# A change to a kernel

A Trainium2 kernel in Tile. Each change is traced through the code before it is run; then its result is given, and at the end why.

## The inputs

From the reference program:

~~~python
D_MODEL = 1024
BATCH = 1
SEQ = 2048
DEPTH = 1
DEC_BATCH = 1
DEC_SEQ = 32
PAST_LEN = 256
CHUNK = 64
MIX_WIDTH = D_MODEL
SB_WIDTH = MIX_WIDTH // 2
SB_HEAD_DIM = 64
N_SB_HEADS = SB_WIDTH // SB_HEAD_DIM
POOL_WIDTH = MIX_WIDTH - SB_WIDTH
POOL_WINDOWS = (2, 4, 8, 16)
N_POOL_GROUPS = len(POOL_WINDOWS)
POOL_GROUP_DIM = POOL_WIDTH // N_POOL_GROUPS
POOL_HIST = 15
D_FF = ((8 * D_MODEL // 3 + 255) // 256) * 256
PLE_DIM = 256
Q_BLOCK = 128
EPS = 1e-6
kernel_name = 'stickbreak_pool_hybrid_stream_step'
_first_inputs = setup_inputs
_narrow_inputs = setup_inputs
~~~

The reference program's inputs, by name, type and shape:

~~~text
x_prompt: float32 [1, 2048, 1024]
x_sample: float32 [1, 32, 1024]
cache_k: float32 [1, 1, 8, 256, 64]
cache_v: float32 [1, 1, 8, 256, 64]
state_pool: float32 [1, 1, 15, 512]
p_prompt: float32 [1, 1, 2048, 256]
p_sample: float32 [1, 1, 32, 256]
g_mix: float32 [1, 1024]
w_in: float32 [1, 1024, 2048]
g_sb_out: float32 [1, 512]
w_pool: float32 [1, 4, 128, 128]
pool_scale: float32 [1, 512]
w_out: float32 [1, 1024, 1024]
g_ffn: float32 [1, 1024]
w_ffn_gate: float32 [1, 1024, 2816]
w_ffn_up: float32 [1, 1024, 2816]
w_ffn_down: float32 [1, 2816, 1024]
g_ple: float32 [1, 1024]
w_ple: float32 [1, 256, 1024]
w_ple_gate: float32 [1, 1024, 1024]
g_final: float32 [1024]
~~~

## The kernel

This version passes the check below. Parts that the changes do not touch are left out, as marked.

~~~python
import collections
from contextlib import ExitStack
import concourse.bass as bass
import concourse.tile as tile
from concourse import mybir
from concourse._compat import with_exitstack
from concourse.masks import make_identity
F32 = mybir.dt.float32
F32R = mybir.dt.float32r
AF = mybir.ActivationFunctionType
ALU = mybir.AluOpType
PSUM = bass.MemoryType.PSUM
DRAM = bass.MemoryType.DRAM
D = 1024
KC = D // 128
SEQ = 2048
DSEQ = 32
PAST = 256
T_ALL = DSEQ + SEQ
NH = 8
HD = 64
SBW = 512
WINS = (2, 4, 8, 16)
HIST = 15
DFF = 2816
NF = DFF // 128
PLE = 256
EPS = 1e-6
G = 4
WB = ((0, 288), (288, 384), (672, 384), (1056, 384), (1440, 384), (1824, 256))
WS = ((0, 1), (2, 3), (4, 5))
WMAX = 384
OB = ((0, 336), (336, 336), (672, 352), (1024, 352), (1376, 352), (1728, 352))
OS = ((0, 1), (2, 3), (4, 5))
OMAX = 352
LAGB, LAGC = 2, 2
NEED = (2, 4, 6)
RAW_BUFS, W_BUFS, LOOK = 3, 3, 1
HX_AHEAD = 2
BETA_BUFS = 7
BG_EVERY = 2
XT_ACT = (1, 3, 5, 7)
HAND_OVER = 3
GPW, SQ_AT = 0, 2
BUBBLE = 8.0
TS_COST = 4.0
LAGE = (1, 3, 6, 6, 6, 6, 6)
PREP_LEAD, PREP_COST = 3, 0.5
ACT_SLOTS, X_SLOTS = 26, 20
RATES = (1.1, 1.2, 0.9, 0.9, 0.9)
def MANUAL(nc):
    return {mybir.EngineType.PE}
def pieces(c0, n):
    out, off = [], 0
    if c0 == 0:
        out.append((0, DSEQ))
        off = DSEQ
    while off < n:
        out.append((off, min(128, n - off)))
        off += 128
    return out
@with_exitstack
# ... lines 63 to 69 left out
):
    nc = tc.nc
    V, S, GP, T = nc.vector, nc.scalar, nc.gpsimd, nc.tensor
    def dma(out, in_, queue=None):
        if out.dtype == F32R:
            out = out.bitcast(F32)
        if in_.dtype == F32R:
            in_ = in_.bitcast(F32)
        (queue or nc.sync).dma_start(out=out, in_=in_)
    const = ctx.enter_context(tc.tile_pool(name="const", bufs=1))
    dram = ctx.enter_context(tc.tile_pool(name="scratch", bufs=1, space=DRAM))
    wpool = ctx.enter_context(tc.tile_pool(name="wpool", bufs=1))
    small = ctx.enter_context(tc.tile_pool(name="small", bufs=4))
    ap = ctx.enter_context(tc.tile_pool(name="att", bufs=1))
    ps_mm = ctx.enter_context(tc.tile_pool(name="ps_mm", bufs=3, space=PSUM))
    ps_x = ctx.enter_context(tc.tile_pool(name="ps_x", bufs=1, space=PSUM))
    ps_z = ctx.enter_context(tc.tile_pool(name="ps_z", bufs=1, space=PSUM))
    ps_tp = ctx.enter_context(tc.tile_pool(name="ps_tp", bufs=2, space=PSUM))
    ps_av = ctx.enter_context(tc.tile_pool(name="ps_av", bufs=1, space=PSUM))
    uid = [0]
    def nm(s):
        uid[0] += 1
        return f"{s}_{uid[0]}"
    phase = {"rest": False, "tail": False, "mm": 0, "tp": 0}
    def av_bank():
        return ps_av.tile([128, 512], F32, tag="av", name=nm("av"))
    def mm_bank():
        phase["mm"] += 1
        if phase["tail"] and phase["mm"] % 6 > 3:
            p, tag = ((ps_z, "z"), (ps_av, "av"))[phase["mm"] % 2]
            return p.tile([128, 512], F32, tag=tag, name=nm("mm"))
        if phase["tail"] and phase["mm"] % 6 == 3 or not phase["tail"] and phase["rest"] and phase["mm"] % 4 == 0:
            return ps_x.tile([128, 512], F32, tag="x", name=nm("mm"))
        return ps_mm.tile([128, 512], F32, tag="mm", name=nm("mm"))
    def tp_bank():
        phase["tp"] += 1
        if not phase["rest"] and phase["tp"] % 3 == 0:
            return ps_x.tile([128, 512], F32, tag="x", name=nm("tp"))
        return ps_tp.tile([128, 512], F32, tag="tp", name=nm("tp"))
    ident = const.tile([128, 128], F32, name="ident")
    make_identity(nc, ident)
    ones = const.tile([128, 1], F32, name="ones")
    GP.memset(ones, 1.0)
    zeros = const.tile([128, 1], F32, name="zeros")
    GP.memset(zeros, 0.0)
    mhalf = const.tile([128, 4], F32, name="mhalf")
    GP.memset(mhalf, -0.5)
    gt = const.tile([128, 32], F32, name="gt")
    goff = {"mix": 0, "ffn": 8, "ple": 16, "sb": 24, "pool": 28}
    def load_gains(keys):
        c0 = goff[keys[0][0]]
        m = sum(src.shape[-1] for _, src in keys) // 128
        gains = const.tile([m, 128], F32, name=nm("gains"))
        for key, src in keys:
            c = goff[key] - c0
            dma(gains[c:c + src.shape[-1] // 128, :], src.rearrange("a (c p) -> (a c) p", p=128))
        def turn():
            bank = tp_bank()
            T.transpose(bank[:, :m], gains, ident[:m, :m])
            S.copy(gt[:, c0:c0 + m], bank[:, :m])
        return turn
    def gcol(key, c):
        return gt[:, goff[key] + c:goff[key] + c + 1]
    recip = const.tile([128, 4, 15], F32, name="recip")
# ... lines 134 to 137 left out
    wp_hi = const.tile([128, 4, 128], F32R, name="wp_hi")
    wp_lo = const.tile([128, 4, 128], F32R, name="wp_lo")
    def split(src, hi, lo):
        S.copy(hi, src)
        V.tensor_sub(lo, src, hi.bitcast(F32))
    wplan = collections.deque()
    wready = collections.deque()
    def wunit():
        while wplan and len(wready) <= LOOK + phase["tail"]:
            plan = wplan.popleft()
            if callable(plan):
                wready.append(plan())
                continue
            src, a, b, eng = plan
            raw = wpool.tile([128, a, b], F32, tag="wraw", name=nm("wraw"), bufs=RAW_BUFS)
            dma(raw, src)
            hi = wpool.tile([128, a, b], F32R, tag="whi", name=nm("whi"), bufs=W_BUFS)
            lo = wpool.tile([128, a, b], F32R, tag="wlo", name=nm("wlo"), bufs=W_BUFS)
            S.copy(hi, raw)
            eng.tensor_sub(lo, raw, hi.bitcast(F32))
            wready.append((hi, lo))
        return wready.popleft()
    def kmaj(src):
        return src.rearrange("(k p) f -> p k f", p=128)
    def plan_col(w, c, eng=V):
        wplan.append((kmaj(w[0, :, c:c + 128]), KC, 128, eng))
    def kpart(w, k, c0=0, c1=128):
        return (w[0][:, k, c0:c1], w[1][:, k, c0:c1])
    def mm3(ps, a, b, first=True, last=True):
        T.matmul(ps, a[0], b[0], start=first, stop=False)
        T.matmul(ps, a[0], b[1], start=False, stop=False)
        T.matmul(ps, a[1], b[0], start=False, stop=last)
    deferred = []
    def defer(n, fn):
        deferred.append([n, fn])
    def tick(all_=False):
        for d in list(deferred):
            d[0] -= 1
            if d[0] <= 0 or all_:
                deferred.remove(d)
                d[1]()
    def flush():
        while deferred:
            tick(True)
    def gemm(ps, terms, first=True, last=True):
        n = len(terms)
        w = ps.shape[-1]
        for i, (a, b) in enumerate(terms):
            mm3(ps, a, b, first and i == 0, last and i == n - 1)
            if i % 2 == 1 and i < n - 1:
                yield 6 * w / 2400.0
        tick()
        yield (2 - n % 2) * 3 * w / 2400.0
    def col_sums(accs, tiles, dim):
        nt = len(tiles)
        ss = small.tile([128, 4], F32, tag="ss", name=nm("ss"))
        bank = tp_bank()
        if any(wd < 128 for _, wd in tiles):
            GP.memset(ss[:, :nt], 1.0)
        for i, (off, wd) in enumerate(tiles):
# ... lines 198 to 208 left out
    def rsqrt_cols(ms, nt):
        r = small.tile([128, 4], F32, tag="r", name=nm("r"))
        GP.tensor_tensor(r[:, :nt], ms[:, :nt], mhalf[:, :nt], op=ALU.pow)
        return r
    def bcast(r, tiles, n, out):
        bank = tp_bank()
        c0 = tiles[0][0]
        for i, (off, wd) in enumerate(tiles):
            T.matmul(bank[:, off - c0:off - c0 + wd], r[:wd, i:i + 1].broadcast_to([wd, 128]), ident[:wd, :wd],
                     start=True, stop=True)
        S.copy(out, bank[:, :n])
    XT = dram.tile([KC, 128, T_ALL], F32, name="xt")
    KS = dram.tile([NH, 128, T_ALL], F32R, name="ks")
    QS = dram.tile([2, 4, 128, T_ALL], F32R, name="qs")
    VS = dram.tile([T_ALL, NH, 128], F32R, name="vs")
    HX = dram.tile([2, KC, 128, T_ALL], F32R, name="hx")
    PEM = dram.tile([2, KC, 128, OMAX], F32, name="pem")
    KSC = dram.tile([NH, 128, PAST], F32R, name="ksc")
    VSC = dram.tile([PAST, NH, 128], F32R, name="vsc")
    def store_k(ks, c, c0, c1, uu):
        for e in range(2):
            dma(ks[2 * c + e, :, c0:c1].rearrange("(a p) n -> p a n", a=2), uu[64 * e:64 * e + 64])
    def rows(c, wd, sample, prompt):
        if c < DSEQ:
            return sample[c:c + wd, :]
        return prompt[c - DSEQ:c - DSEQ + wd, :]
    halo_prev = [None]
    def open_block_pair(sup, xpool, pool):
# ... lines 237 to 239 left out
        def load_x(b):
            for i, (off, wd) in enumerate(st["TL"][b]):
                tag, bufs = ("yt", 2) if b == 1 and i > 0 else ("xn", 4)
                xn = pool.tile([128, D], F32, tag=tag, name=nm("xn"), bufs=bufs)
                dma(xn[:wd, :], rows(st["C0"][b] + off, wd, x_sample[0], x_prompt[0]))
                st["xs"][b].append(xn)
# ... lines 246 to 251 left out
        def prep(b, c):
            n, c0 = st["N"][b], st["C0"][b]
            hh, hl = (xpool.tile([128, WMAX], F32R, tag=t, name=nm(t), bufs=16 + HX_AHEAD)[:, :n] for t in ("hh", "hl"))
            st["hx"][b].append((hh, hl))
            spare = ((ps_av, "av"), (ps_x, "x"), (ps_z, "z"))
            if sup[0] == 0 and c % 5 > 1:
                p, tag = spare[c % 5 - 2]
                bank = p.tile([128, 512], F32, tag=tag, name=nm("prep"))
            else:
                bank = tp_bank()
            for i, (off, wd) in enumerate(st["TL"][b]):
                T.transpose(bank[:, off:off + wd], st["xs"][b][i][:wd, c * 128:(c + 1) * 128], ident[:wd, :wd])
            xt = pool.tile([128, WMAX], F32, tag="xt", name=nm("xt"), bufs=3)[:, :n]
            S.activation(hh, bank[:, :n], AF.Copy, scale=gcol("mix", c))
# ... lines 266 to 277 left out
    def project(sup, pool, st, following):
        N, C0, TL, hx, xs = (st[k] for k in ("N", "C0", "TL", "hx", "xs"))
        r, rbc = {}, {}
        def tmp(b, tag, bufs=2, dt=F32):
            return pool.tile([128, WMAX], dt, tag=tag, name=nm(tag), bufs=bufs)[:, :N[b]]
        def pair(b):
            return st["xpool"].tile([128, 2, WMAX], F32R, tag="uu", name=nm("uu"), bufs=3)[:, :, :N[b]]
        def ahead(b, k):
            while len(hx[b]) <= k:
                st["queue"].popleft()()
        def squares(b):
            ss = small.tile([128, 4], F32, tag="ss", name=nm("ss"))
            if TL[b][0][1] < 128:
                GP.memset(ss, 1.0)
            for i, (off, wd) in enumerate(TL[b]):
                junk = pool.tile([128, D], mybir.dt.bfloat16, tag="kn", name=nm("junk"), bufs=3)
                S.activation(junk[:wd, :], xs[b][i][:wd, :], AF.Square, accum_out=ss[:wd, i:i + 1])
            nt = len(TL[b])
            V.tensor_scalar(ss[:, :nt], ss[:, :nt], 1.0 / D, EPS, op0=ALU.mult, op1=ALU.add)
            r[b] = rsqrt_cols(ss, nt)
        def x_rbc(b):
            rbc[b] = tmp(b, "rbc", 2)
            bcast(r[b], TL[b], N[b], rbc[b])
        def proj_terms(w, b):
            return [(kpart(w, k), hx[b][k]) for k in range(KC)]
# ... lines 303 to 308 left out
        for c in range(8):
            plan_col(w_in, SBW + c * 128 if c < 4 else (c - 4) * 128)
        first = sup[0] == 0
        last = sup[-1] == len(WB) - 1
        L = {b: HIST + N[b] + (HIST if b == 0 else 0) for b in sup}
        segs = {b: [(HIST, 0, DSEQ), (HIST + DSEQ + HIST, DSEQ, N[b] - DSEQ)] if b == 0 else [(HIST, 0, N[b])]
                for b in sup}
        hist_of = {}
        if first:
            sp = pool.tile([HIST, 512], F32, tag="kn", name=nm("sp"), bufs=3)
            dma(sp, state_pool[0, 0])
            spT = pool.tile([128, 4, HIST], F32, tag="halo", name=nm("spT"), bufs=3)
            bank = tp_bank()
            for g in range(4):
                T.transpose(bank[:, 16 * g:16 * g + HIST], sp[:, g * 128:(g + 1) * 128], ident[:HIST, :HIST])
            S.copy(spT, bank[:, :64].rearrange("p (g n) -> p g n", n=16)[:, :, :HIST])
            hist_of[0] = (npool_s[0, 0], DSEQ)
        if last:
            hist_of[sup[-1]] = (npool_p[0, 0], L[sup[-1]] - HIST)
        hist = {b: pool.tile([HIST, 512], F32, tag="kn", name=nm("hist"), bufs=3) for b in hist_of}
        yt = {}
        acc = {b: tmp(b, "acc") for b in sup}
        halo = {}
        def pooled(b, g, ps):
            w = WINS[g]
            up = pool.tile([128, WMAX + 2 * HIST], F32, tag="up", name=nm("up"), bufs=2)[:, :L[b]]
# ... lines 335 to 343 left out
            while sh < w:
                nx = pool.tile([128, WMAX + 2 * HIST], F32, tag="win", name=nm("win"), bufs=2)[:, :L[b]]
                V.tensor_add(nx[:, 2 * sh - 1:], cur[:, 2 * sh - 1:], cur[:, sh - 1:L[b] - sh])
                cur, sh = nx, 2 * sh
            dd = tmp(b, "u", 3)
            for (u0, o0, ln) in segs[b]:
                V.scalar_tensor_tensor(out=dd[:, o0:o0 + ln], in0=cur[:, u0:u0 + ln], scalar=1.0 / w,
# ... lines 351 to 358 left out
            if b in hist_of:
                def tail():
                    bank = tp_bank()
                    h0 = hist_of[b][1]
                    T.transpose(bank[:HIST, :128], up[:, h0:h0 + HIST], ident)
                    S.copy(hist[b][:, g * 128:(g + 1) * 128], bank[:HIST, :128])
                    if g == 3:
                        dma(hist_of[b][0], hist[b])
                defer(1, tail)
            def group_map():
                ps = mm_bank()[:, :N[b]]
                mm3(ps, (wp_hi[:, g, :], wp_lo[:, g, :]), (dh, dl))
                if g == 0:
                    yt[b] = pool.tile([128, 4, WMAX], F32, tag="yt", name=nm("yt"), bufs=2)[:, :, :N[b]]
# ... lines 373 to 375 left out
                else:
                    sq = tmp(b, "sq", 1)
                    S.activation(sq, yt[b][:, g, :], AF.Square)
                    GP.tensor_add(acc[b], acc[b], sq)
# ... lines 380 to 382 left out
        def pool_norm(b):
            rp = col_sums([acc[b]], TL[b], SBW)
            def rest():
                rpb = tmp(b, "sq", 1)
                bcast(rp, TL[b], N[b], rpb)
                def scaled():
                    for g in range(4):
                        u = tmp(b, "u", 3)
                        V.scalar_tensor_tensor(out=u, in0=yt[b][:, g, :], scalar=gcol("pool", g), in1=rpb,
                                               op0=ALU.mult, op1=ALU.mult)
                        uu = pair(b)
                        split(u, uu[:, 0], uu[:, 1])
                        dma(HX[:, 4 + g, :, C0[b]:C0[b] + N[b]].rearrange("a p n -> p a n"), uu)
                defer(1, scaled)
            defer(2, rest)
        halo.update({sup[0] - 1: halo_prev[0]})
        for b in sup:
            halo[b] = pool.tile([128, 4, HIST], F32, tag="halo", name=nm("halo"), bufs=3)
        halo_prev[0] = halo[sup[-1]]
        b0, b1 = sup
        def with_prep(b, ps, w):
            for k in range(KC):
                ahead(b, min(KC - 1, k + PREP_LEAD))
                if k == SQ_AT:
                    squares(b)
                mm3(ps, kpart(w, k), hx[b][k], k == 0, k == KC - 1)
                yield PREP_COST
            tick()
# ... lines 411 to 416 left out
        if first:
            raw = pool.tile([128, 4, 128], F32, tag="kn", name=nm("raw"), bufs=3)
# ... lines 419 to 423 left out
        for i, cost in enumerate(gemm(ps01, proj_terms(w1, b0))):
# ... lines 425 to 446 left out
        def v_out(b, i, half, ps):
            off, wd = TL[b][i]
            v32 = pool.tile([128, 256], F32, tag="u", name=nm("v32"), bufs=3)
            S.activation(v32[:wd, :], ps, AF.Copy, scale=r[b][:wd, i:i + 1])
            vhl = pool.tile([128, 4, 2, HD], F32R, tag="vhl", name=nm("vhl"), bufs=2)
            v4 = v32.rearrange("p (h d) -> p h d", d=HD)
            split(v4[:wd], vhl[:wd, :, 0, :], vhl[:wd, :, 1, :])
            c = C0[b] + off
            dma(VS[c:c + wd, 4 * half:4 * half + 4, :], vhl[:wd].rearrange("p h a d -> p h (a d)"))
            dst, t0 = (nv_s[0, 0], 0) if c == 0 else (nv_p[0, 0], c - DSEQ)
            dma(dst[4 * half:4 * half + 4, t0:t0 + wd, :].rearrange("h t d -> t h d"), v4[:wd], S)
# ... lines 458 to 468 left out
        def k_out(b, c, u):
            tl = TL[b]
            bank = tp_bank()
            kn = pool.tile([128, 4, 2, HD], F32, tag="kn", name=nm("kn"), bufs=3)
# ... lines 473 to 485 left out
        def out_qk(b, c, isk, ps):
            if last and not isk and c >= HAND_OVER:
                u = ap.tile([128, WMAX], F32, tag="bot", name=nm("u"), bufs=3)[:, :N[b]]
                uu = ap.tile([128, 2, WMAX], F32R, tag="aa", name=nm("aa"), bufs=3)[:, :, :N[b]]
# ... lines 490 to 525 left out
    def cache_prep(xpool, pool):
        cks = []
        for t in range(PAST // 128):
            ck = pool.tile([128, NH, HD], F32, tag="xn", name=nm("ck"), bufs=4)
            dma(ck, cache_k[0, 0, :, t * 128:(t + 1) * 128, :].rearrange("h p d -> p h d"))
            cks.append(ck.rearrange("p h d -> p (h d)"))
        for t in range(PAST // 128):
            cv = pool.tile([128, NH, HD], F32, tag="xn", name=nm("cv"), bufs=4)
            dma(cv, cache_v[0, 0, :, t * 128:(t + 1) * 128, :].rearrange("h p d -> p h d"))
            vhl = pool.tile([128, NH, 2, HD], F32R, tag="xn", name=nm("cvhl"), bufs=4)
            split(cv, vhl[:, :, 0, :], vhl[:, :, 1, :])
            dma(VSC[t * 128:(t + 1) * 128], vhl.rearrange("p h a d -> p h (a d)"))
        def keys(c):
            bank = tp_bank()
            for t in range(PAST // 128):
                T.transpose(bank[:, t * 128:(t + 1) * 128], cks[t][:, c * 128:(c + 1) * 128], ident)
            uu = xpool.tile([128, 2, WMAX], F32R, tag="uu", name=nm("uu"), bufs=3)[:, :, :PAST]
            split(bank[:, :PAST], uu[:, 0], uu[:, 1])
            store_k(KSC, c, 0, PAST, uu)
        for c in range(4):
            defer(2 + c, lambda c=c: keys(c))
    def attn_units(gi, qc, qws, segs):
        w = sum(qws)
        qo = [sum(qws[:i]) for i in range(len(qws))]
        attT = ap.tile([128, 4, w], F32, tag="attT", name=nm("attT"), bufs=1)
        def finish_head(h, av):
            hr = slice(64 * (h % 2), 64 * (h % 2) + 64)
            bot = ap.tile([128, w], F32, tag="bot", name=nm("bot"), bufs=3)
            S.copy(bot[hr, :], av[64:128, :w])
            V.tensor_add(attT[hr, h // 2, :], av[0:64, :w], bot[hr, :])
        rel = list(zip(qo, qws))
        box = {}
        def norm0():
            acc = box["acc"] = ap.tile([128, w], F32, tag="bot", name=nm("aacc"), bufs=3)
            S.activation(acc, attT[:, 0, :], AF.Square)
            for c in range(1, 4):
                sq = ap.tile([128, w], F32, tag="bot", name=nm("sq"), bufs=3)
                S.activation(sq, attT[:, c, :], AF.Square)
                GP.tensor_add(acc, acc, sq)
        def norm1():
            box["r"] = col_sums([box["acc"]], rel, SBW)
        def norm2():
            rb = ap.tile([128, w], F32, tag="bot", name=nm("arb"), bufs=3)
            bcast(box["r"], rel, w, rb)
            box["rb"] = rb
        def norm3(c):
            u = ap.tile([128, w], F32, tag="bot", name=nm("u"), bufs=3)
            V.scalar_tensor_tensor(out=u, in0=attT[:, c, :], scalar=gcol("sb", c), in1=box["rb"],
                                   op0=ALU.mult, op1=ALU.mult)
            aa = ap.tile([128, 2, w], F32R, tag="aa", name=nm("aa"), bufs=3)
            split(u, aa[:, 0], aa[:, 1])
            dma(HX[:, c, :, qc:qc + w].rearrange("a p n -> p a n"), aa)
            if c == 3:
                astate["done"] = gi
        for h in range(NH):
            hr = slice(64 * (h % 2), 64 * (h % 2) + 64)
            hd = {"prev": [None] * len(qws)}
            def load_q(h=h, hr=hr, hd=hd):
                t = hd["q"] = ap.tile([128, 2, w], F32R, tag="q", name=nm("q"), bufs=2)
                for half in range(2):
                    dma(t[64 * half:64 * half + 64], QS[:, h // 2, hr, qc:qc + w].rearrange("a p n -> p a n"))
            for si, (ks, vs, kc, kws, diag) in enumerate(segs):
                wk = sum(kws)
                un = {}
                def load(un=un, h=h, hd=hd, ks=ks, vs=vs, kc=kc, kws=kws, wk=wk):
                    if "q" not in hd:
                        load_q(h, slice(64 * (h % 2), 64 * (h % 2) + 64), hd)
                    kt = un["k"] = ap.tile([128, wk], F32R, tag="kt", name=nm("kt"), bufs=3)
                    dma(kt, ks[h, :, kc:kc + wk])
                    vt = un["v"] = ap.tile([128, len(kws), 128], F32R, tag="vt", name=nm("vt"), bufs=3)
                    dma(vt[:kws[0]], vs[kc:kc + wk, h, :].rearrange("(t p) a -> p t a", p=kws[0]))
                    un["b"] = []
                def part_a(i, un=un, hd=hd, kws=kws, wk=wk, diag=diag):
# ... lines 599 to 601 left out
                    z = ps_z.tile([128, 512], F32, tag="z", name=nm("z"))
                    for e in range(2):
                        T.matmul(z[:qw, :wi], hd["q"][:, e, qsl], un["k"][:, :wi], start=(e == 0), stop=(e == 1))
                    beta = ap.tile([128, 384], F32, tag="beta", name=nm("beta"), bufs=BETA_BUFS)
                    keep = ap.tile([128, 385], F32, tag="keep", name=nm("keep"), bufs=5)
# ... lines 607 to 622 left out
                    V.tensor_mul(beta[:qw, :wi], beta[:qw, :wi], keep[:qw, 1:wi + 1])
                    hd["prev"][i] = keep
                    un["b"].append(beta)
                def part_b(j, un=un, kws=kws, diag=diag):
                    k0, kw = sum(kws[:j]), kws[j]
                    i0 = j if diag else 0
                    f0 = qo[i0]
                    bank = tp_bank()
                    for i in range(i0, len(qws)):
                        T.transpose(bank[:kw, qo[i]:qo[i] + qws[i]], un["b"][i][:qws[i], k0:k0 + kw],
                                    ident[:qws[i], :qws[i]])
                    aa = ap.tile([128, 2, w], F32R, tag="aa", name=nm("aa"), bufs=3)
                    ah, al = aa[:, 0], aa[:, 1]
                    split(bank[:kw, f0:w], ah[:kw, f0:w], al[:kw, f0:w])
                    un["a", j] = (ah, al, f0, kw)
                def part_c(j, un=un, hd=hd, h=h, si=si, kws=kws):
                    if si == 0 and j == 0:
                        hd["av"] = av_bank()
                    av = hd["av"]
                    ah, al, f0, kw = un["a", j]
                    end = si == len(segs) - 1 and j == len(kws) - 1
                    T.matmul(av[:, f0:w], un["v"][:kw, j, :], ah[:kw, f0:w], start=(si == 0 and j == 0), stop=False)
                    T.matmul(av[:, f0:w], un["v"][:kw, j, :], al[:kw, f0:w], start=False, stop=end)
                    if end:
                        finish_head(h, av)
                end = si == len(segs) - 1 and h == NH - 1
                m = len(qws)
                cost = m * (m + 1) / 2 if diag else m * len(kws)
                yield (load, [lambda i=i, f=part_a: f(i) for i in range(m)],
                       [(lambda j=j, f=part_b: f(j), lambda j=j, f=part_c: f(j)) for j in range(len(kws))],
                       [norm0, norm1, norm2] + [lambda c=c: norm3(c) for c in range(4)] if end else [], TS_COST if qws[0] < 128 else cost)
    astate = {"done": -1}
    GROUPS = [(0, [DSEQ])] + [(c0 + (DSEQ if c0 == 0 else 0), [128] * ((n if c0 else n - DSEQ) // 128)) for c0, n in WB]
    def all_units():
        prior = []
        for gi, (qc, qws) in enumerate(GROUPS):
            need = (0, 0, 0, 1, 1, 2, 2)[gi]
            if gi == 0:
                segs = [(KS, VS, 0, [DSEQ], True), (KSC, VSC, 0, [128, 128], False)]
            else:
                seg = (KS, VS, qc, qws)
                segs = [seg + (True,)] + [s + (False,) for s in reversed(prior)]
                prior.append(seg)
            for u in attn_units(gi, qc, qws, segs):
                yield (need, gi) + u
    def attention():
        pb, pc, pe = collections.deque(), collections.deque(), collections.deque()
        s = 0
        def late(limit):
# ... lines 672 to 674 left out
            while pb and pb[0][0] <= s and k < limit:
# ... lines 676 to 678 left out
                for e, fe in enumerate(ends):
                    pe.append((s + LAGC + LAGE[e], fe))
                k += 1
            while pe and pe[0][0] <= s:
                pe.popleft()[1]()
        units = all_units()
        nxt = next(units)
        loaded = False
        while nxt is not None:
            need, gi, load, fa, fbc, ends, cost = nxt
            nxt = next(units, None)
            ns = max(len(fa), len(fbc))
            for i in range(ns):
                yield (need, cost / ns)
                if i == 0:
                    if not loaded:
                        load()
                    loaded = False
                if not loaded and nxt is not None and nxt[0] <= att["ready"]:
                    nxt[2]()
                    loaded = True
                if i < len(fa):
                    fa[i]()
# ... lines 702 to 705 left out
            if ends and gi < 2:
                while pb or pc or pe:
                    yield (need, 1.0)
                    late(1)
                    s += 1
        while pb or pc or pe:
            yield (0, 1.0)
            late(1)
            s += 1
    att = {"ready": -1, "gen": attention(), "next": (0, 0.0), "credit": 0.0}
    def step():
        try:
            att["next"] = next(att["gen"])
        except StopIteration:
            att["gen"] = None
# ... lines 721 to 723 left out
    def drive(dense, rate, ready):
        att["ready"] = ready
        for cost in dense:
            att["credit"] += cost * rate
            while att["gen"] is not None and att["credit"] > 0 and att["next"][0] <= ready:
                att["credit"] -= att["next"][1]
# ... lines 730 to 738 left out
    def rest(sup, pool, apool):
        N = {b: OB[b][1] for b in sup}
        C0 = {b: OB[b][0] for b in sup}
        TL = {b: pieces(*OB[b]) for b in sup}
        def tmp(b, tag, bufs=2):
            return pool.tile([128, OMAX], F32, tag=tag, name=nm(tag), bufs=bufs)[:, :N[b]]
        def slot(b):
            return apool.tile([128, 2, OMAX], F32R, tag="as", name=nm("as"), bufs=ACT_SLOTS)[:, :, :N[b]]
        X, h, acc, rbc, mix = {}, {}, {}, {}, {}
        def xslot(b, c):
            x = pool.tile([128, OMAX], F32, tag="xs", name=nm("xs"), bufs=X_SLOTS)[:, :N[b]]
            dma(x, XT[c, :, C0[b]:C0[b] + N[b]])
            return x
        def load_mix(b):
            mix[b] = []
            for c in range(KC):
                p = slot(b)
                dma(p, HX[:, c, :, C0[b]:C0[b] + N[b]].rearrange("a p n -> p a n"))
                mix[b].append((p[:, 0], p[:, 1]))
        def square(b, c, eng=GP):
            if c == 0:
                S.activation(acc[b], X[b][c], AF.Square)
            else:
                sq = tmp(b, "sq", 1)
                S.activation(sq, X[b][c], AF.Square)
                eng.tensor_add(acc[b], acc[b], sq)
        def ready_h(b, c, key):
            p = slot(b)
            hi, lo = p[:, 0], p[:, 1]
            S.activation(hi, X[b][c], AF.Copy, scale=gcol(key, c))
            V.scalar_tensor_tensor(out=lo, in0=X[b][c], scalar=gcol(key, c),
                                   in1=hi.bitcast(F32), op0=ALU.mult, op1=ALU.subtract)
            h[b].append((hi, lo))
            square(b, c)
        def norm1(b):
            rbc[b, "r"] = col_sums([acc[b]], TL[b], D)
        def norm2(b):
            rbc[b] = tmp(b, "rbc", 2)
            bcast(rbc[b, "r"], TL[b], N[b], rbc[b])
        groups = [[0, 1]] + [list(range(f0, f0 + G)) for f0 in range(2, NF, G)]
        def plan_down(fs):
            n = 1024 // len(fs)
            for c in range(0, D, n):
                wplan.append((kmaj(w_down[0, fs[0] * 128:(fs[-1] + 1) * 128, c:c + n]), len(fs), n, V))
        def load_quad(wsrc, f):
            c = f * 128
            w = kmaj(wsrc[0, :, c:c + 256])
            a1 = wpool.tile([128, KC, 128], F32, tag="wraw", name=nm("wraw"), bufs=RAW_BUFS)
            dma(a1, w[:, :, :128])
            r = {"a1": a1, "a11": a1[:, :4], "a12": a1[:, 4:]}
            for key, k in (("a21", 0), ("a22", 4)):
                r[key] = ap.tile([128, 4, 128], F32, tag="aa", name=nm(key), bufs=3)
                dma(r[key], w[:, k:k + 4, 128:])
            return r
        def sums(r):
            for key, tag, bufs, op, x, y in (("s1", "o", 3, GP.tensor_add, "a21", "a22"),
                                             ("s2", "q", 2, GP.tensor_sub, "s1", "a11"),
                                             ("s3", "o", 3, GP.tensor_sub, "a11", "a21"),
                                             ("s4", "q", 2, GP.tensor_sub, "a12", "s2")):
                p = ap if tag == "q" else pool
                r[key] = p.tile([128, 4, 128], F32, tag=tag, name=nm(key), bufs=bufs)
                op(r[key], r[x], r[y])
        UNITS = (("a11", "a12"), ("s1", "s2"), ("s4", "s3"), ("a22",))
        AHEAD = 6
        steps, FIRST = [], {}
        raws = {}
        def plan_quads():
            def emit(j, keys):
# ... lines 807 to 809 left out
                hi = wpool.tile([128, KC, 128], F32R, tag="whi", name=nm("whi"), bufs=W_BUFS)
                lo = wpool.tile([128, KC, 128], F32R, tag="wlo", name=nm("wlo"), bufs=W_BUFS)
# ... lines 812 to 833 left out
        def next_quad():
            if quad["at"] == quad["n"]:
                quad["w"] = wunit()
                quad["at"], quad["n"] = 0, (quad["w"] + (2,))[2]
            i = 4 * quad["at"]
            quad["at"] += 1
            return quad["w"][0][:, i:i + 4], quad["w"][1][:, i:i + 4]
        H = {}
        def home(key, k):
            single = ([("kt", 3, WMAX)] * 3 + [("vt", 3, WMAX)] * 3 + [("beta", BETA_BUFS, 384)] * 7
                      + [("keep", 5, 385)] * 3)
            n = {"t1": k, "t4": 4 + k}.get(key)
            if n is not None:
                return tuple(ap.tile([128, w], F32R, tag=t, name=nm(key), bufs=bufs)[:, :OMAX]
                             for t, bufs, w in single[2 * n:2 * n + 2])
            if key == "t3" and k > 1:
                if k == 2:
                    H["room"] = ap.tile([128, 4, WMAX], F32R, tag="attT", name=nm("t3"), bufs=1)
# ... lines 852 to 855 left out
        def keep_h(key, k, src):
            H[key, k] = home(key, k)
            split(src, *H[key, k])
        def normed(t, b, c):
            V.scalar_tensor_tensor(out=t, in0=X[b][c], scalar=gcol("ffn", c), in1=rbc[b], op0=ALU.mult, op1=ALU.mult)
            return t
        def first_inputs(c):
            if c % 2 == 0:
                H["pair"] = apool.tile([128, 2, OMAX], F32, tag="as", name=nm("hn"), bufs=ACT_SLOTS)
            H["n", c] = normed(H["pair"][:, c % 2, :N[sup[0]]], sup[0], c)
            keep_h("h11" if c < 4 else "h21", c % 4, H["n", c])
        def other_inputs():
            b1 = sup[1]
            def extra():
                return pool.tile([128, OMAX], F32, tag="xs", name=nm("hx"), bufs=X_SLOTS)[:, :N[b1]]
            h12 = {}
            def lower(k):
                h12[k] = normed(tmp(b1, ("acc", "sg")[k // 2]), b1, k)
                t1 = tmp(b1, "t1")
                V.tensor_sub(t1, h12[k], H["n", k])
                keep_h("t1", k, t1)
            def upper(k):
                h22 = normed(extra(), b1, 4 + k)
                t3 = tmp(b1, "t2")
                V.tensor_sub(t3, h22, h12[k])
                t2 = extra()
                V.tensor_add(t2, t3, H["n", k])
                keep_h("t2", k, t2)
                keep_h("h22", k, h22)
                keep_h("t3", k, t3)
                t4 = tmp(b1, "t1")
                GP.tensor_sub(t4, H["n", 4 + k], t2)
                keep_h("t4", k, t4)
            return [lambda f=f, k=k: f(k) for f in (lower, upper) for k in range(4)]
        def h_terms(w, b):
            return [(kpart(w, k), h[b][k]) for k in range(KC)]
        pT = {}
        pns = {}
        def embed_load(b):
            pns[b] = []
            for (off, wd) in TL[b]:
                pn = pool.tile([128, PLE], F32, tag="pn", name=nm("pn"), bufs=4)
                dma(pn[:wd], rows(C0[b] + off, wd, p_sample[0, 0], p_prompt[0, 0]))
                pns[b].append(pn)
        def embed_in(b):
            pT[b] = [(p[:, 0], p[:, 1]) for p in (slot(b), slot(b))]
            for c in range(2):
                bank = tp_bank()
                for i, (off, wd) in enumerate(TL[b]):
                    T.transpose(bank[:, off:off + wd], pns[b][i][:wd, c * 128:(c + 1) * 128], ident[:wd, :wd])
                split(bank[:, :N[b]], *pT[b][c])
            if b == sup[0]:
                embed_load(sup[1])
        def embed_weight(oc):
            raw = pool.tile([128, 2, 128], F32, tag="pw", name=nm("pw"), bufs=2)
            dma(raw, kmaj(w_ple[0, :, oc * 128:(oc + 1) * 128]))
            p = apool.tile([128, 2, 2, 128], F32R, tag="as", name=nm("we"), bufs=ACT_SLOTS)
            split(raw, p[:, 0], p[:, 1])
            return p[:, 0], p[:, 1]
        for b in sup:
# ... lines 916 to 933 left out
        for b in sup:
            X[b], h[b] = {}, []
            acc[b] = tmp(b, "acc", 2)
        for b in sup:
            load_mix(b)
        if tail:
            embed_load(sup[0])
        for b in sup:
            if b == 0:
                yield BUBBLE
            for i, oc in enumerate(range(KC)):
                wu = wunit()
                X[b][oc] = xslot(b, oc)
                ps = mm_bank()[:, :N[b]]
                yield from gemm(ps, [(kpart(wu, k), mix[b][k]) for k in range(KC)])
                V.tensor_add(X[b][oc], X[b][oc], ps)
                if tail:
# ... lines 951 to 965 left out
        def evac_gate(b, pg):
            t1 = tmp(b, "t1")
            V.tensor_mul(t1, pg, rbc[b])
            sg = tmp(b, "sg")
            S.activation(sg, t1, AF.Sigmoid)
            return t1, sg
        def gate_up(f):
            wg = wunit()
            pgs, gv = {}, {}
            out = {}
            b0, b1 = sup
            for b in sup:
                pgs[b] = mm_bank()[:, :N[b]]
                yield from gemm(pgs[b], h_terms(wg, b))
                if f > 0:
                    gv[b] = evac_gate(b, pgs[b])
            if f == 0:
                norm1(b0)
            wu = wunit()
            for b in sup:
                pu = mm_bank()[:, :N[b]]
                yield from gemm(pu, h_terms(wu, b))
                if f == 0:
                    if b == b0:
                        norm1(b1)
                    norm2(b)
                    gv[b] = evac_gate(b, pgs[b])
                t1, sg = gv[b]
                GP.tensor_mul(sg, sg, t1)
                t2 = tmp(b, "t2")
                V.tensor_mul(t2, pu, rbc[b])
                V.tensor_mul(t2, t2, sg)
                p = slot(b)
                hi, lo = p[:, 0], p[:, 1]
                split(t2, hi, lo)
                out[b] = (hi, lo)
            gvals[f] = out
        def down(fs, last):
            ng = len(fs)
            oc_n = 8 // ng
            for u in range(KC // oc_n):
                wd = wunit()
                def terms(j, b, f0=0, f1=ng):
                    return [(kpart(wd, i, j * 128, (j + 1) * 128), gvals[fs[i]][b]) for i in range(f0, f1)]
                opened = {}
                if last and tail and u == 0:
                    for j in range(oc_n):
                        for b in sup:
                            ps = opened[j, b] = mm_bank()[:, :N[b]]
                            yield from gemm(ps, terms(j, b, 0, ng // 2), last=False)
                for j in range(oc_n):
                    oc = u * oc_n + j
                    for b in sup:
                        if opened:
                            ps = opened[j, b]
                            yield from gemm(ps, terms(j, b, ng // 2), first=False)
                        else:
                            ps = mm_bank()[:, :N[b]]
                            yield from gemm(ps, terms(j, b))
                        V.tensor_add(X[b][oc], X[b][oc], ps)
                        if last:
                            ready_h(b, oc, "ple")
        def embedded():
            wes = [embed_weight(0), embed_weight(1)]
            for oc in range(KC):
                if oc + 2 < KC:
                    wes.append(embed_weight(oc + 2))
                we = wes[oc]
                for i, b in enumerate(sup):
                    pe = mm_bank()[:, :N[b]]
                    yield from gemm(pe, [(kpart(we, k), pT[b][k]) for k in range(2)])
                    t = tmp(b, "t2")
                    S.copy(t, pe)
                    dma(PEM[i, oc, :, :N[b]], t)
                if oc == 1:
                    norm1(sup[1])
                if oc == 2:
                    norm2(sup[1])
                    parts.extend(other_inputs())
                for _ in range((0, 0, 2, 2, 1, 0, 1, 0)[oc]):
                    parts.pop(0)()
        parts = []
        def strassen():
            b0, b1 = sup
            n = N[b0]
            sgr = {}
            def prod(ps, inputs):
                w = next_quad()
                yield from gemm(ps, [(kpart(w, k), inputs[k]) for k in range(4)])
            def evac(j, x, b, t):
                src, f = steps[j]
                f += x
                if src is w_gate:
                    tag, p, bufs = ("xs", pool, X_SLOTS) if x or b == b1 or j < AHEAD else ("keep", ap, 5)
                    g = sgr[f, b] = p.tile([128, 385 if p is ap else OMAX], F32, tag=tag, name=nm("g"), bufs=bufs)[:, :n]
                    S.activation(g, t, AF.Silu)
                else:
                    V.tensor_mul(t, t, sgr.pop((f, b)))
                    p = slot(b)
                    split(t, p[:, 0], p[:, 1])
                    gvals.setdefault(f, {})[b] = (p[:, 0], p[:, 1])
            def plus(tag, x, y):
                t = tmp(b0, tag, 2)
                V.tensor_add(t, x, y)
                return t
            p1 = {}
            def front(j):
                pa = mm_bank()[:, :n]
                yield from prod(pa, [H["h11", k] for k in range(4)])
                if 3 <= j < 5:
                    p1[j] = ap.tile([128, 385], F32, tag="keep", name=nm("p1"), bufs=5)[:, :n]
                elif j == 5:
                    p1[j] = tmp(b0, "sq", 1)
                else:
                    p1[j] = ap.tile([128, WMAX], F32, tag="bot", name=nm("p1"), bufs=3)[:, :n]
                S.copy(p1[j], pa)
                pa = mm_bank()[:, :n]
                yield from prod(pa, [H["h21", k] for k in range(4)])
                evac(j, 0, b0, plus("t1", pa, p1[j]))
# ... lines 1085 to 1088 left out
            for j in range(len(steps)):
                if j >= AHEAD:
                    yield from front(j)
                p5 = mm_bank()[:, :n]
                yield from prod(p5, [H["t1", k] for k in range(4)])
                pa = mm_bank()[:, :n]
                yield from prod(pa, [H["t2", k] for k in range(4)])
                u2 = plus("t2", pa, p1.pop(j))
                u4 = plus("acc", p5, u2)
                pa = mm_bank()[:, :n]
                yield from prod(pa, [H["h22", k] for k in range(4)])
                V.tensor_add(u4, pa, u4)
                evac(j, 0, b1, u4)
                pa = mm_bank()[:, :n]
                yield from prod(pa, [H["t3", k] for k in range(4)])
                V.tensor_add(u2, pa, u2)
                evac(j, 1, b1, plus("t1", p5, u2))
                pa = mm_bank()[:, :n]
                yield from prod(pa, [H["t4", k] for k in range(4)])
                V.tensor_add(u2, pa, u2)
                evac(j, 1, b0, u2)
                if FIRST.get(j):
                    yield from down(groups[FIRST[j] - 1], False)
        gvals = {}
        pend = None
        if tail:
            yield from embedded()
            yield from strassen()
        for fs in groups if not tail else ():
            for i, f in enumerate(fs):
                yield from gate_up(f)
                if i == 0 and pend:
                    yield from down(pend, False)
            pend = fs
        pend = groups[-1]
        for b in sup:
            h[b] = []
            acc[b] = tmp(b, "acc", 2)
        if not tail:
            embed_load(sup[0])
        yield from down(pend, True)
        b0, b1 = sup
        def gated(b, oc, we, pg):
            if tail:
                pe = we
            else:
                pe = mm_bank()[:, :N[b]]
                yield from gemm(pe, [(kpart(we, k), pT[b][k]) for k in range(2)])
            if oc == 0:
                if b == b1 and not tail:
                    norm2(b1)
                acc[b] = tmp(b, "acc", 2)
            t1, sg = evac_gate(b, pg)
            t2 = tmp(b, "t2")
            V.tensor_mul(t2, sg, pe)
            V.tensor_add(X[b][oc], X[b][oc], t2)
            if not (tail and b == b1 and oc == KC - 1):
                square(b, oc, V if tail else GP)
        def embed_pair():
            for oc in range(KC):
                wg, we = wunit(), embed_weight(oc)
                pgs = {}
                for b in sup:
                    pgs[b] = mm_bank()[:, :N[b]]
                    yield from gemm(pgs[b], h_terms(wg, b))
                    if oc == 0:
                        norm1(b)
                        if b == b1:
                            norm2(b0)
                        embed_in(b)
                        yield 0.8
                for b in sup:
                    yield from gated(b, oc, we, pgs[b])
        def embed_single(b):
            held = None
            for oc in range(KC):
                wg = wunit()
                pe = apool.tile([128, OMAX], F32, tag="as", name=nm("pe"), bufs=ACT_SLOTS)[:, :N[b]]
                dma(pe, PEM[sup.index(b), oc, :, :N[b]])
                pg = mm_bank()[:, :N[b]]
                yield from gemm(pg, h_terms(wg, b))
                if b == b0 and oc < 2:
                    norm1(sup[oc])
# ... lines 1172 to 1177 left out
                if held is not None:
                    yield from gated(b, oc - 1, *held)
                held = pe, pg
            yield from gated(b, KC - 1, *held)
        left = []
        def back(bank, b, i, oc):
            off, wd = TL[b][i]
            T.transpose(bank[:wd, oc % 4 * 128:(oc % 4 + 1) * 128], X[b][oc][:, off:off + wd], ident)
        def last_left(i):
            if i == 0:
                left.append(gain_row())
            off, wd = TL[b1][i]
            bank = (ps_av, ps_z)[i % 2].tile([128, 512], F32, tag=("av", "z")[i % 2], name=nm("left"))
            for oc in range(4):
                back(bank, b1, i, oc)
            o = apool.tile([128, 512], F32, tag="as", name=nm("o"), bufs=ACT_SLOTS)
            V.tensor_mul(o[:wd], bank[:wd, :], left[0][:wd, :512])
            left.append(o)
        def last_final():
            b = b1
            nt = len(TL[b])
            sq = tmp(b, "sq", 1)
            S.activation(sq, X[b][KC - 1], AF.Square)
            banks = [mm_bank() for _ in range(nt)]
            for oc in range(4, KC - 1):
                for i in range(nt):
                    back(banks[i], b, i, oc)
            r = col_sums([acc[b], sq], TL[b], D)
            for i in range(nt):
                back(banks[i], b, i, KC - 1)
            for i, (off, wd) in enumerate(TL[b]):
                out = rows(C0[b] + off, wd, y_sample[0], y_prompt[0])
                o = left[1 + i]
                S.activation(o[:wd], o[:wd], AF.Copy, scale=r[:wd, i:i + 1])
                dma(out[:, :512], o[:wd])
                o = apool.tile([128, 512], F32, tag="as", name=nm("o"), bufs=ACT_SLOTS)
                V.scalar_tensor_tensor(out=o[:wd], in0=banks[i][:wd, :], scalar=r[:wd, i:i + 1],
                                       in1=left[0][:wd, 512:], op0=ALU.mult, op1=ALU.mult)
                dma(out[:, 512:], o[:wd])
        def gain_row():
            gfin = wpool.tile([128, D], F32, tag="wraw", name=nm("gfin"), bufs=RAW_BUFS)
            dma(gfin, g_final.rearrange("(a d) -> a d", a=1).broadcast_to([128, D]))
            return gfin
        def finals(bs):
            gfin = gain_row()
            yield
            yield
# ... lines 1225 to 1228 left out
            for b in bs:
                for i, (off, wd) in enumerate(TL[b]):
                    for half in range(2):
                        if tail:
                            o = apool.tile([128, 512], F32, tag="as", name=nm("o"), bufs=ACT_SLOTS)
                        else:
                            o = pool.tile([128, 512], F32, tag="o", name=nm("o"), bufs=3)
                        cs = slice(half * 512, (half + 1) * 512)
                        bank = tp_bank()
                        for j in range(4):
                            back(bank, b, i, 4 * half + j)
# ... lines 1240 to 1254 left out
    with tc.manual_schedule(engines=MANUAL(nc)):
        with tc.tile_pool(name="proj", bufs=1) as pool, tc.tile_pool(name="projx", bufs=1) as xpool:
            opened = {0: open_block_pair(WS[0], xpool, pool)}
            def following(i):
                if i < len(WS):
                    opened[i] = open_block_pair(WS[i], xpool, pool)
                return opened.get(i)
            for i, sup in enumerate(WS):
                drive(project(sup, pool, opened[i], lambda: following(i + 1)), RATES[i - 1] if i else 0.0, i - 1)
        phase["rest"] = True
        with tc.tile_pool(name="rest", bufs=1, reuse_waits="tile") as apool,                 tc.tile_pool(name="restx", bufs=1, reuse_waits="tile") as pool:
            for i, sup in enumerate(OS):
                drive(rest(sup, pool, apool), RATES[2 + i], 2)
_INS = ['x_prompt', 'x_sample', 'cache_k', 'cache_v', 'state_pool', 'p_prompt', 'p_sample',
        'g_mix', 'w_in', 'g_sb_out', 'w_pool', 'pool_scale', 'w_out', 'g_ffn', 'w_ffn_gate',
        'w_ffn_up', 'w_ffn_down', 'g_ple', 'w_ple', 'w_ple_gate', 'g_final']
_OUTS = [((1, SEQ, D), 'float32'), ((1, DSEQ, D), 'float32'),
# ... lines 1272 to 1275 left out
def kernel(**inputs):
# ... lines 1277 to 1280 left out
    from concourse.bass_utils import run_bass_kernel_spmd as _run
    nc = _bacc.Bacc("TRN2", target_bir_lowering=False, num_devices=1, dynamic_dma_scratch_size=2048)
    arrays, args = {}, []
    for name in _INS:
        a = _np.ascontiguousarray(inputs[name])
        arrays[f"in_{name}_dram"] = a
        args.append(nc.dram_tensor(f"in_{name}_dram", a.shape, _mybir.dt.from_np(a.dtype), kind="ExternalInput").ap())
    for i, (shape, dtype) in enumerate(_OUTS):
        dt = _mybir.dt.from_np(_np.dtype(dtype))
        args.append(nc.dram_tensor(f"out_{i}_dram", shape, dt, kind="ExternalOutput").ap())
# ... lines 1291 to 1295 left out
~~~

## The check

Each version is built for the chip and then run in the instruction-level simulator with its race detector on. The run must end, and the outputs must be finite and agree with the reference within bounds. A version can fail by a data race, a semaphore race, a deadlock, NaN or inf, wrong values, a read of memory that it has not written, or a refusal by the build. The simulator fills memory that was never written with NaN and refuses most reads of bytes that still belong to an earlier tile. Tile gives a tile its slot at its first write; tiles of one tag take their slots in the order in which the code first writes them, while other ready work may be reordered; a deadlock over slots is found when the kernel is built.

## Change 1, to the kernel above

~~~diff
--- before.py
+++ after.py
@@ -47,6 +47,8 @@
 LAGE = (1, 3, 6, 6, 6, 6, 6)
 PREP_LEAD, PREP_COST = 3, 0.5
 ACT_SLOTS, X_SLOTS = 26, 20
+LAST_DOWN = 0.5
+WARM = 16
 RATES = (1.1, 1.2, 0.9, 0.9, 0.9)
 def MANUAL(nc):
     return {mybir.EngineType.PE}
@@ -108,6 +110,9 @@
         return ps_tp.tile([128, 512], F32, tag="tp", name=nm("tp"))
     ident = const.tile([128, 128], F32, name="ident")
     make_identity(nc, ident)
+    idle = ps_av.tile([128, 512], F32, tag="av", name="idle")
+    for i in range(WARM):
+        T.transpose(idle[:, i % 4 * 128:(i % 4 + 1) * 128], ident, ident)
     ones = const.tile([128, 1], F32, name="ones")
     GP.memset(ones, 1.0)
     zeros = const.tile([128, 1], F32, name="zeros")
@@ -900,7 +905,7 @@
         def embed_in(b):
             pT[b] = [(p[:, 0], p[:, 1]) for p in (slot(b), slot(b))]
             for c in range(2):
-                bank = tp_bank()
+                bank = mm_bank() if b == sup[0] else tp_bank()
                 for i, (off, wd) in enumerate(TL[b]):
                     T.transpose(bank[:, off:off + wd], pns[b][i][:wd, c * 128:(c + 1) * 128], ident[:wd, :wd])
                 split(bank[:, :N[b]], *pT[b][c])
@@ -1034,9 +1039,10 @@
                 for i, b in enumerate(sup):
                     pe = mm_bank()[:, :N[b]]
                     yield from gemm(pe, [(kpart(we, k), pT[b][k]) for k in range(2)])
-                    t = tmp(b, "t2")
+                    tag, bufs, w = (("bot", 3, WMAX), ("bot", 3, WMAX))[i]
+                    t = ap.tile([128, w], F32, tag=tag, name=nm("pe"), bufs=bufs)[:, :N[b]]
                     S.copy(t, pe)
-                    dma(PEM[i, oc, :, :N[b]], t)
+                    dma(PEM[i, oc, :, :N[b]], t, S)
                 if oc == 1:
                     norm1(sup[1])
                 if oc == 2:
@@ -1126,7 +1132,8 @@
             acc[b] = tmp(b, "acc", 2)
         if not tail:
             embed_load(sup[0])
-        yield from down(pend, True)
+        for cost in down(pend, True):
+            yield cost * LAST_DOWN
         b0, b1 = sup
         def gated(b, oc, we, pg):
             if tail:
@@ -1148,9 +1155,15 @@
             for oc in range(KC):
                 wg, we = wunit(), embed_weight(oc)
                 pgs = {}
+                for b in sup if oc == 0 else ():
+                    pgs[b] = mm_bank()[:, :N[b]]
+                    yield from gemm(pgs[b], h_terms(wg, b)[:6], last=False)
                 for b in sup:
-                    pgs[b] = mm_bank()[:, :N[b]]
-                    yield from gemm(pgs[b], h_terms(wg, b))
+                    if oc:
+                        pgs[b] = mm_bank()[:, :N[b]]
+                        yield from gemm(pgs[b], h_terms(wg, b))
+                    else:
+                        yield from gemm(pgs[b], h_terms(wg, b)[6:], first=False)
                     if oc == 0:
                         norm1(b)
                         if b == b1:
@@ -1187,7 +1200,7 @@
             if i == 0:
                 left.append(gain_row())
             off, wd = TL[b1][i]
-            bank = (ps_av, ps_z)[i % 2].tile([128, 512], F32, tag=("av", "z")[i % 2], name=nm("left"))
+            bank = tp_bank()
             for oc in range(4):
                 back(bank, b1, i, oc)
             o = apool.tile([128, 512], F32, tag="as", name=nm("o"), bufs=ACT_SLOTS)
@@ -1209,7 +1222,7 @@
                 out = rows(C0[b] + off, wd, y_sample[0], y_prompt[0])
                 o = left[1 + i]
                 S.activation(o[:wd], o[:wd], AF.Copy, scale=r[:wd, i:i + 1])
-                dma(out[:, :512], o[:wd])
+                dma(out[:, :512], o[:wd], S)
                 o = apool.tile([128, 512], F32, tag="as", name=nm("o"), bufs=ACT_SLOTS)
                 V.scalar_tensor_tensor(out=o[:wd], in0=banks[i][:wd, :], scalar=r[:wd, i:i + 1],
                                        in1=left[0][:wd, 512:], op0=ALU.mult, op1=ALU.mult)
~~~

### Trace

1. Hunks in order.
   - Constants `LAST_DOWN` and `WARM`.
   - `idle` in `ps_av` tag "av" takes 16 transposes of `ident`.
   - `embed_in` takes two `mm_bank()` tiles for `sup[0]`, so `phase["mm"]` advances by 2 more.
   - `embedded` stages in `ap` tag "bot" and stores to `PEM` on the scalar queue.
   - The costs of the last `down` are halved.
   - `embed_pair` at oc 0 opens both `pgs` banks with 6 terms, then closes each with 2.
   - `last_left` uses `tp_bank()`, and one output DMA moves to the scalar queue.

2. `idle`: who writes `ident` first? `make_identity(nc, ident)` stands before the transposes, and Tile adds the wait. Trips 0, 1 and 15 write columns 0:128, 128:256 and 384:512, 2 KiB in all, which is one bank. All operands are fp32, in is SBUF and out is PSUM, which is legal. Nobody reads `idle`. The next "av" tile is in `prep` at c = 2, and it waits for the release after trip 15. Nothing there depends on a later instruction.

3. `PEM` staging: `("bot", 3, WMAX)` is 384 fp32, and `[:, :N[b]]` uses 352. At i = 0 and 1 for oc 0, then at oc 7, `S.copy(t, pe)` writes 352 columns and the DMA reads the same 352. A third tile fills the tag and a fourth waits for the first DMA. The later reader in `embed_single` reads DRAM tile `PEM`, a tracked tile, so moving the issuer to the scalar queue needs no queue order. No cast occurs, F32 to F32, so a scalar-issued DMA is legal.

4. Costs: `yield cost * LAST_DOWN` only changes how much attention is interleaved. Does a generator value get lost? `down` yields numbers only, so no matmul is dropped.

5. The accumulation split: `gemm(pgs[b], h_terms(wg, b)[:6], last=False)` starts with `start=True` on term 0. The remainder passes `first=False`, so terms 6 and 7 add. b0 and b1 have different banks, so b1's start clears nothing of b0. `h[b]` holds 8 entries after the last `down`. The sum covers terms 0 to 7 once each, so values are right. `wg` stays current, since no `wunit()` falls between.

6. `last_left` on "tp" with 2 slots: four transposes, then `V.tensor_mul` frees the bank; i = 2 waits for i = 0. Its multiply needs only `left[0]`, from a DMA. `o` is written before `S.activation` and then its DMA. This closes.

7. Bank lifetimes in `embed_pair`, oc 0, non-tail. Let pg(b0) have mm number n. The code's calls are then:
   - n: pg(b0)
   - n+1: pg(b1)
   - n+2, n+3: `embed_in(b0)`
   - n+4: pe(b0)
   - n+5: pe(b1)

   The old numbers were n, n+1, n+2, n+3, since `embed_in` used "tp". `phase["rest"] and phase["mm"] % 4 == 0` gives `ps_x`, which has one slot; the others use three "mm" slots. Numbers 4 apart can now both be in "x" while the earlier one is held.

8. Pair n and n+4: pe(b0) waits for pg(b0) to be read by `V.tensor_mul(t1, pg, rbc[b])`. `rbc[b0]` comes from `norm2(b0)`, traced before pe(b0). The vector instruction is ready and may go ahead, so this pair is harmless.

9. Pair n+1 and n+5: pg(b1) is released by `evac_gate(b1, pg)`, which needs `rbc[b1]`. In `gated` the order is `pe = mm_bank()`, then `gemm(pe, ...)`, and only afterwards `if b == b1 and not tail: norm2(b1)`. `norm2` runs `bcast`, whose `T.matmul` is on PE, and `manual_schedule(engines=MANUAL(nc))` keeps PE in written order. If n+1 is a multiple of 4, pe(b1)'s first matmul waits for pg(b1)'s release, the release waits for the multiply, the multiply waits for `bcast`, and `bcast` stands behind that first matmul. That is a cycle.

10. Does n ≡ 3 mod 4 occur? Let P be the count when `rest` begins. Per non-tail superblock before `embed_pair`: `w_out` 8 × 2 = 16; `gate_up` 22 × 4 = 88; six groups of `down`, 16 each = 96. The sum is 200 ≡ 0. So for OS[0], n = P + 201 ≡ P + 1. `embed_pair` then takes 6 + 7 × 4 = 34. For OS[1], n = P + 234 + 201 = P + 435 ≡ P + 3. The cycle appears in OS[0] for P ≡ 2 and in OS[1] for P ≡ 0: any even P meets it.

11. P itself lies partly in left-out lines of `project`. What is visible: four group maps per block, hence 8 per pair; pool, q and k columns served per block, 8 + 16; and v served as `v_out(b, i, half, ps)` with 256 columns per half. Tiles per pair are 6, 6, 5, so one bank per tile and half gives 34. Then P = 3 × 32 + 34 = 130 ≡ 2 and n = 331: pg(b1) is 332 and pe(b1) is 336, both in "x". Halves counted twice keep P even under tile packing too. Only an unseen odd use, or an unseen reset of the counter, escapes.

12. The "mm" slots otherwise: with n ≡ 1, A, B, C are "mm", D is "x", E takes C's freed slot, and F takes A's or E's. The free-pool choice closes that. In the tail, `mm % 6` sends three of any six successive calls to the three "mm" slots and one each to "x", "z" and "av". Strassen's `p5` is held over three further calls and `last_final` holds three, so the shifted counter does no harm there.

13. Weighing: values, operands and DRAM ordering close. The one open fault is the x bank held by pg(b1) when pe(b1) asks for it, with `norm2(b1)` behind it on PE. It does not depend on timing, and for an even count the build's slot allocation should find it. The forecast is a deadlock, with the residual doubt in the unseen bank count of `project`.

Verdict before the run: it deadlocks (chance of passing: 30 in 100).

### Result

The version deadlocked.

~~~text
DeadlockException: Deadlock detected!
Tile xs_3943_18638 (needed by I-18639, InstDMACopy from kernel.py::80) is waiting for a slot of tag 'xs' of pool 'restx' (bufs=20); all of that tag's slots are held by xs_1798_8065, xs_1811_8130, xs_1828_8216, xs_1840_8272, xs_1853_8334, xs_1865_8390, xs_1881_8455, xs_1898_8533, xs_1912_8600, xs_1928_8684, xs_1940_8740, xs_1953_8802, xs_1965_8858, xs_1981_8923, xs_1998_9001, xs_2012_9068, xs_3869_18297, xs_3886_18375, xs_3906_18464, xs_3927_18566.
Tile q_3828_18198 (needed by I-18199, InstDMACopy from kernel.py::80) is waiting for a slot of tag 'q' of pool 'att' (bufs=2); all of that tag's slots are held by q_3442_16377, q_3659_17410.
Tile vt_3570_17020 (needed by I-17021, InstDMACopy from kernel.py::80) is waiting for a slot of tag 'vt' of pool 'att' (bufs=3); all of that tag's slots are held by vt_3444_16382, vt_3478_16535, vt_3524_16778.
Tile kt_3660_17413 (needed by I-17414, InstDMACopy from kernel.py::80) is waiting for a slot of tag 'kt' of pool 'att' (bufs=3); all of that tag's slots are held by kt_3523_16776, kt_3569_17018, kt_3625_17242.
Tile whi_3683_17491 (needed by I-17493, InstTensorCopy from kernel.py::161) is waiting for a slot of tag 'whi' of pool 'wpool' (bufs=3); all of that tag's slots are held by whi_3558_16955, whi_3614_17176, whi_3648_17332.
Tile wraw_3784_17961 (needed by I-17962, InstDMACopy from kernel.py::80) is waiting for a slot of tag 'wraw' of pool 'wpool' (bufs=3); all of that tag's slots are held by wraw_3682_17489, wraw_3716_17653, wraw_3749_17809.
Tile mm_3606_17152 (needed by I-17153, InstMatmult from kernel.py::172) is waiting for a slot of tag 'x' of pool 'ps_x' (bufs=1); all of that tag's slots are held by mm_3568_16999.
Tile pn_5686_27302 (needed by I-27303, InstDMACopy from kernel.py::80) is waiting for a slot of tag 'pn' of pool 'restx' (bufs=4); all of that tag's slots are held by pn_5610_26875, pn_5611_26877, pn_5612_26879, pn_5685_27300.
[cut]
~~~

## Trying a fix

Step 9 found the cycle: `mm_3606`, likely pe(b1), wants the single "x" slot held by `mm_3568`, likely pg(b1). Sixteen old `xs` tiles still held point to OS[0]. The repair must put `bcast` ahead of the waiting matmul on PE; moving `norm2(b1)` keeps the split.

~~~diff
--- before.py
+++ after.py
@@ -1140,9 +1140,9 @@
                 pe = we
             else:
+                if oc == 0 and b == b1:
+                    norm2(b1)
                 pe = mm_bank()[:, :N[b]]
                 yield from gemm(pe, [(kpart(we, k), pT[b][k]) for k in range(2)])
             if oc == 0:
-                if b == b1 and not tail:
-                    norm2(b1)
                 acc[b] = tmp(b, "acc", 2)
             t1, sg = evac_gate(b, pg)
~~~

`norm1(b1)` is already traced, so `bcast` can finish, the multiply in `evac_gate` can read pg(b1), and "x" is free for pe(b1) whatever the parity. The two "rbc" slots suffice: the gate phase has finished with the old pair. The residual risk is a second fault hidden behind this one, in the tail's shifted banks or in `last_left` on "tp"; neither count shows one. Chance of passing: 82 in 100.

The patched version passed the check.

The pass confirms that the order of `norm2(b1)` against pe(b1) was the fault, and the patch cures it; the patched version was not run on a chip. Every hunk stays. What it gives up is the chance for pe(b1)'s gemm to stand ahead of that `bcast` on PE. The try's "must" was too strong: putting `tp_bank()` back in `embed_in` would also part the pair, but would drop that hunk. No hunk was tested alone.

## Why change 1 failed

The rule that decides comes from the code: the "x" tag of `ps_x` has one slot, a slot is released after its last reader, and `MANUAL(nc)` keeps TensorE in written order. A release must therefore need no TensorE instruction written after the waiting one. Before the change `embed_in` took its banks from "tp", so pg(b1) and pe(b1) stood two calls apart and never shared "x".

On a chip. The build stops while the instructions are being ordered, so no program exists and nothing reaches a chip.

The trace in hindsight. The forecast was right. Step 9 decided it, with the call spacing of step 7.

Step 11 rested on left-out lines of `project`. The result bears out the residue P ≡ 2 mod 4, not the value 130: the `xs` names put the stall in the first superblock, as step 10 gives for that residue.

Step 6 also leaned on the unprinted callers of `last_left`. The patched version keeps `bank = tp_bank()` there, which settles that doubt for this check. It also keeps the split gemm, the warm-up transposes, the scalar-queue stores and the `mm_bank()` tiles of `embed_in`, so the shifted counter of step 12 passed the check as well.

To carry over. When a change adds calls to a helper that rotates banks by a counter, recount which calls land in the one-slot bank. For each pair there, check that the earlier tile's release needs no TensorE instruction written after the later tile's first matmul.
